# A change to a kernel

A Trainium2 kernel in raw Bass. Each change is traced through the code before it is run; then its result is given, and at the end why.

## The inputs

From the reference program:

~~~python
D_MODEL = 1024
BATCH = 1
SEQ = 512
DEPTH = 1
GRID_W = 64
CTX_LEN = 256
N_MIXERS = 4
EPS = 1e-6
N_MOD = 6
FNET_GROUPS = 4
FNET_GROUP_DIM = D_MODEL // FNET_GROUPS
NA_HEADS = 16
NA_HEAD_DIM = D_MODEL // NA_HEADS
NA_WIN_ROWS = 8
NA_WIN_COLS = 16
SG_CHUNK = 128
SG_GROUPS = 4
SG_DIM = D_MODEL
SG_GROUP_DIM = SG_DIM // SG_GROUPS
ATT_HEADS = 16
ATT_KV_HEADS = 4
ATT_GROUP = ATT_HEADS // ATT_KV_HEADS
ATT_HEAD_DIM = D_MODEL // ATT_HEADS
ATT_Q_BLOCK = 128
ROPE_THETA = 10000.0
FFN_DIM = 2816
FFN_CONV = 3
CONV_WIDTH = D_MODEL
CONV_K = 3
RET_HEADS = 4
RET_QK_DIM = D_MODEL // RET_HEADS
RET_V_DIM = 2 * RET_QK_DIM
RET_QK = RET_HEADS * RET_QK_DIM
RET_V = RET_HEADS * RET_V_DIM
CHUNK = 128
ROPE_BASE = 10000.0
D_FF = -(-8 * D_MODEL // (3 * 256)) * 256
IN_SIZES = (CONV_WIDTH, CONV_WIDTH, CONV_WIDTH, RET_QK, RET_QK, RET_V, RET_V, D_MODEL, D_MODEL)
N_IN = sum(IN_SIZES)
_drawn_inputs = setup_inputs
def setup_inputs(seed=0):
    out = dict(first_inputs(seed))
    for name, value in second_inputs(seed + 1).items():
        if name != "x":
            out[name + "_2"] = value
    return out
def setup_inputs(seed=0):
    import zlib
    import numpy as np
    out = dict(_drawn_inputs(seed))
    spreads = {}
    factors = {'b_mod': 3.503,
     'g_norm_mix': 8.0,
     'g_norm_ffn': 6.199,
     'b_ffn_conv': 21.598,
     'g_ret_2': 3.775}
    for name, (base, spread) in spreads.items():
        noise = np.random.default_rng([zlib.crc32(name.encode()), seed]).standard_normal(out[name].shape)
        drawn = base * np.exp(spread * noise) if base else spread * noise
        out[name] = jnp.asarray(drawn.astype(out[name].dtype))
    for name, factor in factors.items():
        out[name] = (out[name] * factor).astype(out[name].dtype)
    return out
~~~

## The kernel

This version passes the check below. Parts that the changes do not touch are left out, as marked.

~~~python
from contextlib import ExitStack
import numpy as np
import concourse.bass as bass
from concourse import mybir
P = 128
D = 1024
T = 512
KT = D // P
TT = T // P
FF = 2816
FT = FF // P
GROUP = 256
HEADS, QK, V = 4, 256, 512
QT, VT = QK // P, V // P
EPS = 1e-6
PANEL = 8 * P
RAW, SPLIT = 4, 2
MOD_STEPS = 2
MOD_LOADS = KT // MOD_STEPS
MOD_AFTER = {0: 2, 4: 3, 7: 4}
MOD_DIRECT = (2, 2, 0, 0, 0, 0)
PAIR = 2
QUAD = 4
DOWN = FT // 2
REL = T + (TT - 1) * P
FNET = 0
UP = [FNET + KT, 0]
DN = [UP[0] + PAIR * FT, 0]
MIX = DN[0] + 2 * DOWN
GATE = MIX + 3 * KT
HEAD0 = GATE + 2 * KT
HEAD1 = HEAD0 + 2 * QT + VT + KT + VT
HEADP = 2 * QT + VT + VT + VT
ROUT = HEAD1 + (HEADS - 1) * HEADP
WO = ROUT + VT
UP[1] = WO + KT
DN[1] = UP[1] + PAIR * FT
PANELS = DN[1] + 2 * DOWN
XC, GB, GC, WQ, WK, WV, GSW, GA, GR = np.cumsum([0, D, D, D, D, D, 2 * D, 2 * D, D]).tolist()
VECTORS = [("c", KT), ("b_mod", 6 * KT), ("g_norm_mix", KT),
# ... lines 41 to 47 left out
COLS = _n
EARLY = AT["g_norm_ffn"]
S_XR, S_DFT, S_DFTD, S_U = 0, 8, 12, 14
S_CONV, S_RET, S_MERGE, S_Q, S_K, S_V, S_S = 0, 0, 4, 8, 10, 12, 16
# ... lines 52 to 65 left out
def build(nc, t, out):
    F32, F32R = mybir.dt.float32, mybir.dt.float32r
    ALU, ACT = mybir.AluOpType, mybir.ActivationFunctionType
    MUL, ADD, SUB = ALU.mult, ALU.add, ALU.subtract
    ds = bass.ds
    ctx = ExitStack()
    with ctx:
        def sb(name, shape, dt=F32):
            return ctx.enter_context(nc.sbuf_tensor(name, shape, dt))
        def sem(name):
            return ctx.enter_context(nc.semaphore(name))
        res = sb("res", [P, KT, T])
        act_hi, act_lo = sb("act_hi", [P, KT, T], F32R), sb("act_lo", [P, KT, T], F32R)
# ... lines 79 to 87 left out
        mod = sb("mod", [P, 6 * KT])
# ... lines 89 to 93 left out
        ps = ctx.enter_context(nc.psum_tensor("ps", [P, 8, T], F32))
        early = tmp[:, 4, :]
        dec, silu_c, gain_mix, shift_dc, udc = (early[:, EARLY + 8 * i:EARLY + 8 * (i + 1)] for i in range(5))
# ... lines 97 to 102 left out
        tmp_flat = tmp[:, :, :].rearrange("p s t -> p (s t)")
        tmp_wide = tmp[:, 5:7, :].rearrange("p s t -> p (s t)")[:, 0:REL]
        def col(name, i=0):
            return cols[:, ds(i + AT[name] - EARLY, 1)]
        def early_cols(name, i, n):
            return early[:, AT[name] + i:AT[name] + i + n]
        def late_cols(name, n):
            return cols[:, AT[name] - EARLY:AT[name] - EARLY + n]
        def u_tile(m):
            return tmp[:, 0, :] if m == 0 else ps[:, m % 7, :]
        def f32(ap):
            return ap.bitcast(F32)
        def mod_place(c, k):
            if c == 1:
                return k - KT // 2 if k >= KT // 2 else None
            return k if c == 0 else (k + KT // 2) % KT
        def mod_weights(c, k, n=1):
            at = mod_place(c, k)
            return modw_res[:, k:k + n, :] if at is None else modw[:, at:at + n, :]
        def mod_loaded(c, k):
            at = mod_place(c, k)
            if at is None:
                return modw_res_loaded[k // MOD_STEPS], 16
            before = [b for b in range(c) if any(mod_place(b, j) == at for j in range(KT))]
            return modw_loaded[at // MOD_STEPS], 16 * (len(before) + 1)
        def mod_acc(c):
            first = 2 if c in (1, 3) else 5
            return tmp_flat[:, first * T:first * T + D - MOD_DIRECT[c] * P]
        x_loaded = [sem(f"x_loaded{i}") for i in range(TT)]
        early_loaded, dft_loaded, dftd_loaded, cols_loaded, dec_loaded = sem("early_loaded"), sem("dft_loaded"), sem("dftd_loaded"), sem("cols_loaded"), sem("dec_loaded")
        rope_loaded, ident_loaded, xt_loaded, rel_loaded = sem("rope_loaded"), sem("ident_loaded"), sem("xt_loaded"), sem("rel_loaded")
        modw_loaded = [sem(f"modw_loaded{i}") for i in range(MOD_LOADS)]
        modw_res_loaded = [sem(f"modw_res_loaded{i}") for i in range(MOD_LOADS // 2)]
        raw_loaded = [sem(f"raw_loaded{i}") for i in range(RAW)]
        dft_hi_made, dft_split = sem("dft_hi_made"), sem("dft_split")
        hi_made, split_done, panel_used = sem("hi_made"), sem("split_done"), sem("panel_used")
        consts_set = sem("consts_set")
        chain, act_chain = sem("chain"), sem("act_chain")
        silu_c_made, x_squared, x_std, x_rstd = sem("silu_c_made"), sem("x_squared"), sem("x_std"), sem("x_rstd")
        xr_hi_made, xr_made = sem("xr_hi_made"), sem("xr_made")
        lg_exp, lg_made = sem("lg_exp"), sem("lg_made")
        mod_step, mod_direct, mod_summed, u_scale_made, gate2_made = (
            sem(n) for n in ("mod_step", "mod_direct", "mod_summed", "u_scale_made", "gate2_made"))
        res_scaled, sums_ready, o_recip = sem("res_scaled"), sem("sums_ready"), sem("o_recip")
        u_done, u0_copied, u_hi_made, u_made = sem("u_done"), sem("u0_copied"), sem("u_hi_made"), sem("u_made")
        f_ready, f_done, f_q_copied, f_made, f_hi_made = sem("f_ready"), sem("f_done"), sem("f_q_copied"), sem("f_made"), sem("f_hi_made")
        act_ready = sem("act_ready")
        fnet_done, fnet_free = sem("fnet_done"), sem("fnet_free")
        res_squared, squares_added = sem("res_squared"), sem("squares_added")
        norm_summed, norm_std, norm_rstd = sem("norm_summed"), sem("norm_std"), sem("norm_rstd")
        norm_spread, normed, norm_hi_made = sem("norm_spread"), sem("normed"), sem("norm_hi_made")
        up_done, conv_step, silu_made, prod_made, prod_hi_made, wide_ready = (
            [sem(f"{n}{f}") for f in range(2)]
            for n in ("up_done", "conv_step", "silu_made", "prod_made", "prod_hi_made", "wide_ready"))
        dn_done, dn_free = [sem("dn_done0"), sem("dn_done1")], [sem("dn_free0"), sem("dn_free1")]
# ... lines 158 to 175 left out
        def _(sp):
            def view(w, k):
                return w.rearrange("(k p) n -> p k n", k=k)
            w_up = view(t["w_ffn_up"], KT)
            w_in = view(t["w_in_2"], KT)
            w_out_r = t["w_r_out_2"].rearrange("(h k p) n -> p h k n", h=HEADS, k=VT)
            def panel(p, slot, src, blocks, first=False):
                if not first:
                    sp.wait_ge(split_done, p - RAW + 1)
                dst = raw[:, slot, :].rearrange("p (k n) -> p k n", k=blocks)
                sp.dma_start(dst, src).then_inc(raw_loaded[slot], 16)
            def mod_chunk(c):
                for k in range(0, KT, MOD_STEPS):
                    at = mod_place(c, k)
                    if at is None:
                        sp.wait_ge(xr_made, TT)
                        sp.wait_ge(xr_hi_made, TT)
                    before = [(b, j) for b in range(c) for j in range(KT) if at is not None and mod_place(b, j) == at]
                    if before:
                        b, j = before[-1]
                        sp.wait_ge(mod_step, b * KT + j + MOD_STEPS)
                        if MOD_DIRECT[b]:
                            sp.wait_ge(mod_direct, sum(n > 0 for n in MOD_DIRECT[:b + 1]))
                    sp.dma_start(mod_weights(c, k, MOD_STEPS), view(t["w_mod"], KT)[:, k:k + MOD_STEPS, c * D:(c + 1) * D]
                                 ).then_inc(mod_loaded(c, k)[0], 16)
            w_fnet = view(t["w_fnet_out"], KT)
            def fnet_panel(m):
                panel(FNET + m, m % RAW, w_fnet[:, :, m * P:(m + 1) * P], KT, first=m < RAW)
            sp.dma_start(early[:, 0:EARLY], t["columns"][:, 0:EARLY]).then_inc(early_loaded, 16)
            sp.dma_start(raw[:, 0:2, :].rearrange("p s n -> p (s n)").rearrange("p (k n) -> p k n", k=TT),
                         view(t["dft_tokens"], TT)).then_inc(dft_loaded, 16)
            for a in range(TT):
                sp.dma_start(x_tok[:, a, :], t["x"][a * P:(a + 1) * P, :]).then_inc(x_loaded[a], 16)
            mod_chunk(0)
            mod_chunk(1)
            sp.dma_start(raw[:, 2, :].rearrange("p (k n) -> p k n", k=2), view(t["dft_features"], 2)).then_inc(dftd_loaded, 16)
            sp.wait_ge(dft_split, 2)
            fnet_panel(0)
            fnet_panel(1)
            mod_chunk(2)
            sp.dma_start(cols[:, :], t["columns"][:, EARLY:]).then_inc(cols_loaded, 16)
            sp.dma_start(ident[:, :], t["identity"]).then_inc(ident_loaded, 16)
            sp.dma_start(dec, t["decays"]).then_inc(dec_loaded, 16)
            sp.wait_ge(mod_step, KT + KT // 2)
            sp.wait_ge(mod_direct, 2)
            sp.dma_start(res[:, :, :], view(t["x_t"], KT)).then_inc(xt_loaded, 16)
            sp.wait_ge(dft_split, 3)
            fnet_panel(2)
            fnet_panel(3)
            mod_chunk(3)
            fnet_panel(4)
            fnet_panel(5)
            mod_chunk(4)
            fnet_panel(6)
            fnet_panel(7)
            sp.dma_start(rope[:, :, :], t["rope"].rearrange("s p n -> p s n")).then_inc(rope_loaded, 16)
            def up_panels(f, j, u):
                base = UP[f] + PAIR * j
                slot = (UP[f] + PAIR * u) % RAW
                if f == 0:
                    g, v = w_up[:, :, ds(j * P, P)], w_up[:, :, ds(j * P + FF, P)]
                else:
                    g, v = (view(t[n], KT)[:, :, ds(j * P, P)] for n in ("w_ff_gate_2", "w_ff_up_2"))
                panel(base, slot, g, KT)
                panel(base + 1, (slot + 1) % RAW, v, KT)
            def ffn_panels(f, w_down, peel=0):
                for j in range(peel):
                    up_panels(f, j, j % 2)
                if peel:
                    mod_chunk(5)
                with sp.Fori(peel // 2, FT // 2) as i:
                    for u in range(2):
# ... lines 248 to 261 left out
            def rel_table(h):
                if isinstance(h, int):
                    assert h == 0
                else:
                    sp.wait_ge(s_decayed, h * TT)
                sp.dma_start(decay[:, :], t["relative"]).then_inc(rel_loaded, 16)
            def head_projections(h, base, b0):
                for u in range(2 * QT):
                    src = w_in[:, :, ds(h * QK + (WQ, WK)[u // QT] + (u % QT) * P, P)]
                    panel(base + u, (b0 + u) % RAW, src, KT)
                for u in range(VT):
                    src = w_in[:, 2 * u:2 * u + 2, ds(h * V + WV, V)]
                    panel(base + 2 * QT + u, (b0 + u) % RAW, src, 2)
            def head_gate(h, base, b0):
                for u in range(VT):
                    panel(base + u, (b0 + u) % RAW, w_in[:, :, ds(h * V + GSW + u * P, P)], KT)
            def ret_out(h, base, b0):
                for u in range(VT):
                    if isinstance(h, int):
                        src = w_out_r[:, h, :, 2 * u * P:2 * (u + 1) * P]
                    else:
                        src = w_out_r[:, ds(h, 1), :, 2 * u * P:2 * (u + 1) * P].rearrange("p h k n -> p (h k) n")
                    panel(base + u, (b0 + u) % RAW, src, VT)
# ... lines 285 to 302 left out
            for m in range(KT):
                sp.wait_ge(out_made, m + 1)
                sp.dma_start(out[m * P:(m + 1) * P, :], gates[:, m, :]).then_inc(out_stored, 16)
            sp.wait_ge(out_stored, 16 * KT)
        @block.gpsimd
        def _(pool):
# ... lines 309 to 312 left out
            for n, (slots, s0) in enumerate((((0, 1), S_DFT), ((1, 2), S_DFT + 2), ((2, 3), S_DFTD))):
# ... lines 314 to 319 left out
                nc.gpsimd.tensor_tensor(dst_lo, src, f32(dst_hi), SUB).then_inc(dft_split, 1)
            def split(p, slot, two, loads, first=False):
                pool.wait_ge(raw_loaded[slot], loads)
                if not first:
                    pool.wait_ge(panel_used, p - SPLIT + 1)
                nc.gpsimd.tensor_tensor(w_hi[:, two, 0:1], raw[:, slot, 0:1], zero[:, :], ADD)
                nc.gpsimd.tensor_scalar(w_hi[:, two, 1:], raw[:, slot, 1:], 1.0, 0.0, MUL, ADD).then_inc(hi_made, 1)
                pool.wait_ge(hi_made, p + 1)
                nc.gpsimd.tensor_tensor(w_lo[:, two, :], raw[:, slot, :], f32(w_hi[:, two, :]), SUB).then_inc(split_done, 1)
            for p in range(RAW):
                split(p, p, p % SPLIT, 16, first=p < SPLIT)
                if p == SPLIT - 1:
                    for m in range(KT):
                        pool.wait_ge(f_hi_made, m + 1)
                        nc.gpsimd.tensor_tensor(act_lo[:, m, :], tmp[:, 1 + 2 * (m % 2), :], f32(act_hi[:, m, :]), SUB
                                                ).then_inc(f_ready, 1)
            with pool.Fori(1, PANELS // RAW) as i:
                for u in range(RAW):
                    split(i * RAW + u, u, u % SPLIT, i * 16 + 16)
        @block.tensor
        def _(pe):
            mm = nc.tensor.matmul
            def product(o, w, wl, a, al, start, stop, opens=False):
                ins = mm(o, w, a, start=start, stop=False)
                if opens:
                    ins.then_inc(panel_used, 1)
                mm(o, wl, a, start=False, stop=False)
                return mm(o, w, al, start=False, stop=stop)
            def w_block(two, b, n=P):
                return w_hi[:, two, b * n:(b + 1) * n], w_lo[:, two, b * n:(b + 1) * n]
            def tile(o, p, two, a_hi, a_lo, ready=None, k=KT, part=0, parts=1):
                if part == 0:
                    pe.wait_ge(split_done, p + 1)
                for b in range(k):
                    if ready:
                        pe.wait_ge(ready[0], ready[1] + b + 1)
                    ins = product(o, *w_block(two, parts * b + part), a_hi[:, b, :], a_lo[:, b, :], b == 0, b == k - 1,
                                  opens=not (isinstance(p, int) and p == 0) and part == 0 and b == 0)
                return ins
            def dft_tokens(tiles):
                for k in range(TT):
                    if tiles[0] == 0:
                        pe.wait_ge(xr_made, k + 1)
                    for m in tiles:
                        ins = product(ps[:, m % 7, :], xr_hi[:, k, m * P:(m + 1) * P], xr_lo[:, k, m * P:(m + 1) * P],
                                      wide_hi[:, S_DFT + k, :], wide_lo[:, S_DFT + k, :], k == 0, k == TT - 1)
                        if k == TT - 1:
                            ins.then_inc(u_done, 1)
            def mod_blocks(c):
                for k in range(0, KT, MOD_STEPS):
                    pe.wait_ge(*mod_loaded(c, k))
                for u in range(KT - MOD_DIRECT[c], KT):
                    for k in range(KT):
                        ins = mm(ps[:, 7, c * KT + u:c * KT + u + 1], mod_weights(c, k)[:, 0, u * P:(u + 1) * P],
                                 silu_c[:, k:k + 1], start=k == 0, stop=k == KT - 1)
                ins.then_inc(mod_direct, 1)
            def mod_sums(c):
                pe.wait_ge(mod_step, KT * (c + 1))
                for u in range(KT - MOD_DIRECT[c]):
                    ins = mm(ps[:, 7, c * KT + u:c * KT + u + 1], mod_acc(c)[:, u * P:(u + 1) * P], ones[:, 0:1],
                             start=True, stop=True)
                ins.then_inc(mod_summed, 1)
            pe.wait_ge(dft_split, 2)
            pe.wait_ge(consts_set, 3)
            dft_tokens(range(4))
            dft_tokens([4])
            pe.wait_ge(silu_c_made, 1)
            mod_blocks(0)
            dft_tokens([5])
            dft_tokens([6])
            mod_sums(0)
            pe.wait_ge(u0_copied, 1)
            dft_tokens([7])
            mod_blocks(1)
            mod_sums(1)
            pe.wait_ge(dft_split, 3)
            half = T // 2
            for m in range(KT):
                if m < 3:
                    pe.wait_ge(u_made, 2 * m + 3)
                else:
                    pe.wait_ge(f_made, 3 * (m - 2))
                pe.wait_ge(u_made, m // 2 * 2 + 2)
                g, e = m // 2, m % 2
                for part, (c0, n) in enumerate(((0, half + 2), (half, half))):
                    for k in range(2):
                        sl = slice(part * GROUP + e * P, part * GROUP + (e + 1) * P)
                        ins = product(ps[:, 1 + 2 * (m % 3) + part, 0:n], wide_hi[:, S_DFTD + k, sl], wide_lo[:, S_DFTD + k, sl],
                                      wide_hi[:, S_U + 2 * g + k, c0:c0 + n], wide_lo[:, S_U + 2 * g + k, c0:c0 + n],
                                      k == 0, k == 1)
                ins.then_inc(f_done, 1)
            pe.wait_ge(f_made, 3 * KT)
            for m in range(KT):
                if m >= 4:
                    pe.wait_ge(fnet_free, m - 3)
                tile(ps[:, m % 4, :], FNET + m, m % 2, act_hi, act_lo, (f_ready, 0) if m == 0 else None
                     ).then_inc(fnet_done, 1)
                if m in MOD_AFTER:
                    mod_sums(MOD_AFTER[m])
            def norm(n, sums, spreads, bank_sum, banks, s_in, n_in, s_sum, s_rstd, n_rstd, s_out):
                pe.wait_ge(s_in, n_in)
                for i, sq in enumerate(sums):
                    for a in range(TT):
                        ins = mm(ps[:, bank_sum, TT * i + a:TT * i + a + 1], sq[:, a * P:(a + 1) * P], ones[:, 0:1],
                                 start=True, stop=True)
                ins.then_inc(s_sum, 1)
                pe.wait_ge(s_rstd, n_rstd)
                for i, diag in enumerate(spreads):
                    for a in range(TT):
                        ins = mm(ps[:, banks[i], a * P:(a + 1) * P], ones[:, :], diag[:, a * P:(a + 1) * P],
                                 start=True, stop=True)
                ins.then_inc(s_out, 1)
            def ffn_up(f, act_base):
                def pair(j, u, first=False):
                    if not first:
                        pe.wait_ge(prod_made[f], j - 1)
                    for s in range(PAIR):
                        tile(ps[:, 2 * u + s, :], j * PAIR + UP[f] + s, s, act_hi, act_lo,
                             (act_ready, act_base) if first and u + s == 0 else None).then_inc(up_done[f], 1)
                for j in range(2):
                    pair(j, j, first=True)
                with pe.Fori(1, FT // 2) as i:
                    for u in range(2):
                        pair(i * 2 + u, u)
            def down_panel(f, q, k, two, p, order, start=False, stop=False, a0=None):
                pe.wait_ge(split_done, p + 1)
                if q == 0:
                    pe.wait_ge(wide_ready[f], k * 2 + 2)
                for n, (o, c) in enumerate(order):
                    a_hi, a_lo = (w[:, k * 2 + c, :] for w in (wide_hi, wide_lo))
                    ins = product(ps[:, 4 * q + o, :], *w_block(two, c * QUAD + o), a_hi, a_lo, start and c == 0, stop and c == 1,
                                  opens=n == 0)
                    if stop and c == 1:
                        ins.then_inc(dn_done[f], 1)
            def ffn_down(f):
                pe.wait_ge(prod_made[f], FT)
                by_c = [(o, c) for c in range(2) for o in range(QUAD)]
                by_o = [(o, c) for o in range(QUAD) for c in range(2)]
                for q in range(2):
                    p = DN[f] + q * DOWN
                    if f == 0 and q == 1:
                        mod_sums(5)
                        pe.wait_ge(gate2_made, 1)
                    down_panel(f, q, 0, p % 2, p, by_c, start=True)
                    with pe.Fori(0, (DOWN - 3) // 2) as i:
                        for u in range(2):
                            down_panel(f, q, i * 2 + u + 1, (p + 1 + u) % 2, i * 2 + p + 1 + u, by_c)
                    down_panel(f, q, DOWN - 2, (p + DOWN - 2) % 2, p + DOWN - 2, by_c)
                    down_panel(f, q, DOWN - 1, (p + DOWN - 1) % 2, p + DOWN - 1, by_o, stop=True)
            norm(0, [tmp[:, 0, :]], [tmp[:, 2, :]], 4, [5], squares_added, KT - 1, norm_summed, norm_rstd, 1, norm_spread)
            ffn_up(0, 0)
            ffn_down(0)
            norm(1, [tmp[:, 0, :], tmp[:, 1, :]], [tmp[:, 3, :], tmp[:, 4, :]], 0, [1, 2],
                 squares_added, 2 * (KT - 1), norm_summed, norm_rstd, 2, norm_spread)
            def conv_tiles(j, u, first=False):
                if not first:
                    pe.wait_ge(mix_free, j - 1)
                for s in range(3):
                    tile(ps[:, (3 + 3 * u + s) % 8, :], j * 3 + MIX + s, (u + s) % 2, act_hi, act_lo,
                         (act_ready, KT) if first and u + s == 0 else None).then_inc(mix_done, 1)
            for j in range(2):
                conv_tiles(j, j, first=True)
            with pe.Fori(1, KT // 2) as i:
                for u in range(2):
                    conv_tiles(i * 2 + u, u)
            pe.wait_ge(mix_free, KT - 1)
            for g in range(4):
                tile(ps[:, 1 + g, :], GATE + g, g % 2, act_hi, act_lo).then_inc(gate_done, 1)
            with pe.Fori(1, 2 * KT // 4) as i:
                for u in range(4):
                    pe.wait_ge(gate_free, i * 4 + u - 3)
                    tile(ps[:, 1 + u, :], i * 4 + GATE + u, u % 2, act_hi, act_lo).then_inc(gate_done, 1)
            pe.wait_ge(mix_free, KT)
            pe.wait_ge(gate_free, 2 * KT)
            def head_projections(h, base):
                for u in range(2 * QT):
                    if u == 2 * QT - 1 and not isinstance(h, int):
                        pe.wait_ge(ret_made, h * VT)
                    tile(ps[:, u, :], base + u, u % 2, act_hi, act_lo).then_inc(qk_done, 1)
                for u in range(VT):
                    p = base + 2 * QT + u
# ... lines 501 to 509 left out
            def scores(h):
                pe.wait_ge(rot_ready, h * 2 * QT + 2 * QT)
                for a in range(TT):
                    sl = slice(a * P, (a + 1) * P)
                    for k in range(QT):
                        ins = product(ps[:, a, :], wide_hi[:, S_K + k, sl], wide_lo[:, S_K + k, sl],
                                      wide_hi[:, S_Q + k, :], wide_lo[:, S_Q + k, :], k == 0, k == QT - 1)
                    ins.then_inc(s_done, 1)
            def attend(h):
                pe.wait_ge(v_ready, h * TT + TT)
                for e in range(VT):
                    sl = slice(e * P, (e + 1) * P)
                    for k in range(TT):
                        if e == 0:
                            pe.wait_ge(s_ready, h * TT + k + 1)
                        ins = product(ps[:, 4 + e, :], wide_hi[:, S_V + k, sl], wide_lo[:, S_V + k, sl],
                                      wide_hi[:, S_S + k, :], wide_lo[:, S_S + k, :], k == 0, k == TT - 1)
                    ins.then_inc(o_done, 1)
            def head_gate(h, base):
                pe.wait_ge(mid_free, h * KT + KT)
                for e in range(VT):
                    if e >= 2:
                        pe.wait_ge(gsw_silu, h * VT + e - 1)
                    tile(ps[:, e % 2, :], base + e, e % 2, act_hi, act_lo).then_inc(gsw_done, 1)
                    if e == 0:
                        pe.wait_ge(o_added, h * (VT - 1) + VT - 1)
# ... lines 536 to 561 left out
            for m in range(KT):
# ... lines 563 to 566 left out
                tile(ps[:, m % 4, :], HEAD0 + 2 * QT + VT + m, m % 2, wide_hi[:, S_CONV:S_CONV + KT, :],
                     wide_lo[:, S_CONV:S_CONV + KT, :], (mix_ready, 0) if m == 0 else None).then_inc(mid_done, 1)
            attend(0)
            head_gate(0, HEAD1 - VT)
# ... lines 571 to 579 left out
            for m in range(KT):
                if m >= 4:
                    pe.wait_ge(wo_free, m - 3)
                tile(ps[:, 4 + m % 4, :], WO + m, m % 2, wide_hi[:, S_MERGE:S_MERGE + KT, :], wide_lo[:, S_MERGE:S_MERGE + KT, :],
                     (merge_ready, 0) if m == 0 else None).then_inc(wo_done, 1)
            norm(2, [tmp[:, 0, :]], [tmp[:, 2, :]], 4, [5], squares_added, 3 * (KT - 1), norm_summed, norm_rstd, 3, norm_spread)
            ffn_up(1, 2 * KT)
# ... lines 587 to 589 left out
        def _(act):
            do = nc.scalar.activation
            def hi_of(dst, src, made, **how):
                do(dst, src, ACT.Identity, **how).then_inc(made, 1)
            act.wait_ge(early_loaded, 16)
            do(silu_c, early_cols("c", 0, KT), ACT.Silu).then_inc(silu_c_made, 1)
            act.wait_ge(consts_set, 3)
            do(small[:, 6, 0:1], eps[:, :], ACT.Sqrt)
            def x_squares(a):
                act.wait_ge(x_loaded[a], 16)
                if a:
                    act.wait_ge(x_squared, a)
                do(tmp[:, 0:2, :].rearrange("p s t -> p (s t)"), x_tok[:, a, :], ACT.Square,
                   accum_out=small[:, 0, a:a + 1]).then_inc(x_squared, 1)
                act.wait_ge(x_squared, a + 1)
                do(small[:, 1, a:a + 1], small[:, 0, a:a + 1], ACT.Sqrt, scale=1.0 / D, bias=eps[:, :]).then_inc(x_std, 1)
            def x_hi(a):
                act.wait_ge(x_rstd, a + 1)
                hi_of(xr_hi[:, a, :], x_tok[:, a, :], xr_hi_made, scale=small[:, 2, a:a + 1])
# ... lines 609 to 617 left out
            do(tmp[:, 0, :], ps[:, 0, :], ACT.Identity).then_inc(u0_copied, 1)
            act.wait_ge(u_scale_made, 3)
            do(wide_hi[:, S_U:S_U + KT, 0:1], udc.rearrange("p (k o) -> p k o", o=1), ACT.Identity)
            for m in range(KT):
                hi_of(wide_hi[:, S_U + m, 1:T], u_tile(m)[:, 1:T], u_hi_made, scale=gain_mix[:, m:m + 1])
            def f_hi(m):
                act.wait_ge(f_made, 3 * (m + 1))
                hi_of(act_hi[:, m, :], tmp[:, 1 + 2 * (m % 2), :], f_hi_made)
# ... lines 626 to 637 left out
            def squares(n, free, two=False):
                do(small[:, 6, 0:1], eps[:, :], ACT.Sqrt)
                for m in range(KT):
                    act.wait_ge(free, m + 1)
                    if m >= 2:
                        act.wait_ge(squares_added, n * (KT - 1) + m - 1)
                    if two:
                        do(tmp[:, 1 if m == 0 else 3, :], res[:, m, :], ACT.Square, scale=col("g_final", m))
                    do(tmp[:, 0 if m == 0 else 2 if two else 1, :], res[:, m, :], ACT.Square).then_inc(res_squared, 1)
            def norm_hi(n, shift=False):
                act.wait_ge(norm_summed, n + 1)
                bank = (4, 0, 4, 0)[n]
                do(small[:, 0, :], ps[:, bank, 0:TT], ACT.Sqrt, scale=1.0 / D, bias=eps[:, :]).then_inc(norm_std, 1)
                if n == 1:
                    act.wait_ge(sums_ready, 1)
                    do(small[:, 3, :], small[:, 2, :], ACT.Sqrt, scale=1.0 / D, bias=eps[:, :]).then_inc(norm_std, 1)
                if n < 3:
                    for k in range(KT):
                        act.wait_ge(normed, n * KT + k + 1)
                        hi_of(act_hi[:, k, :], tmp[:, 5 + k % 2, :], norm_hi_made,
                              **({"bias": mod[:, 3 * KT + k:3 * KT + k + 1]} if shift else {}))
            def ffn_gate(f):
                def pair(j, u):
                    if f == 0:
                        act.wait_ge(conv_step[f], j * 3 + 3)
                        do(tmp[:, 1, :], tmp[:, 0, :], ACT.Silu).then_inc(silu_made[f], 1)
                    else:
                        act.wait_ge(up_done[f], j * 2 + 1)
                        do(tmp[:, 1, :], ps[:, 2 * u, :], ACT.Silu).then_inc(silu_made[f], 1)
                    act.wait_ge(prod_made[f], j + 1)
                    do(wide_hi[:, j, :], tmp[:, 2, :], ACT.Identity
                       ).then_inc(prod_hi_made[f], 1)
# ... lines 670 to 712 left out
                def gate(e):
                    act.wait_ge(gsw_done, h * VT + e + 1)
                    do(tmp[:, e, :], ps[:, e % 2, :], ACT.Silu).then_inc(gsw_silu, 1)
                def ret_hi(e):
                    act.wait_ge(ret_made, h * VT + e + 1)
                    hi_of(wide_hi[:, S_RET + e, :], tmp[:, e, :], ret_hi_made)
# ... lines 719 to 740 left out
        def _(dve):
            tt, ts, stt = nc.vector.tensor_tensor, nc.vector.tensor_scalar, nc.vector.scalar_tensor_tensor
            links = [0]
            def link(ins):
                links[0] += 1
                ins.then_inc(chain, 1)
                dve.wait_ge(chain, links[0])
            def lo_of(dst, src, hi, made, ready, n):
                dve.wait_ge(made, n)
                tt(dst, src, f32(hi), SUB).then_inc(ready, 1)
            def x_rstds(a):
                dve.wait_ge(x_std, a + 1)
                nc.vector.reciprocal(small[:, 2, a:a + 1], small[:, 1, a:a + 1]).then_inc(x_rstd, 1)
            def x_lo(a):
                dve.wait_ge(x_rstd, a + 1)
                dve.wait_ge(xr_hi_made, a + 1)
                stt(out=xr_lo[:, a, :], in0=x_tok[:, a, :], scalar=small[:, 2, a:a + 1], in1=f32(xr_hi[:, a, :]),
                    op0=MUL, op1=SUB).then_inc(xr_made, 1)
            x_rstds(0)
            x_lo(0)
            x_rstds(1)
            x_rstds(2)
            x_lo(1)
            x_rstds(3)
            x_lo(2)
            x_lo(3)
            def mod_chunk(c):
                if c == 2:
                    dve.wait_ge(mod_summed, 1)
                acc = mod_acc(c)
                for k in range(KT):
                    w = mod_weights(c, k)[:, 0, 0:D - MOD_DIRECT[c] * P]
                    if k % MOD_STEPS == 0:
                        dve.wait_ge(*mod_loaded(c, k))
                    if k == 0:
                        ts(acc, w, silu_c[:, 0:1], None, MUL).then_inc(mod_step, 1)
                    else:
                        dve.wait_ge(mod_step, KT * c + k)
                        stt(out=acc, in0=w, scalar=silu_c[:, k:k + 1], in1=acc, op0=MUL, op1=ADD).then_inc(mod_step, 1)
            def mod_columns(c0, c1):
                s = slice(c0 * KT, c1 * KT)
                b = early_cols("b_mod", c0 * KT, (c1 - c0) * KT)
                dve.wait_ge(mod_summed, c1)
                return tt(mod[:, s], ps[:, 7, s], b, ADD)
            dve.wait_ge(silu_c_made, 1)
            mod_chunk(0)
            mod_chunk(1)
            link(mod_columns(0, 2))
            stt(out=gain_mix, in0=mod[:, KT:2 * KT], scalar=1.0, in1=early_cols("g_norm_mix", 0, KT),
                op0=ADD, op1=MUL).then_inc(u_scale_made, 1)
            ts(shift_dc, mod[:, 0:KT], float(T), None, MUL).then_inc(u_scale_made, 1)
            dve.wait_ge(u_scale_made, 2)
            dve.wait_ge(u_done, KT)
            dve.wait_ge(u0_copied, 1)
            nc.vector.tensor_copy(udc[:, 0:1], tmp[:, 0, 0:1])
            nc.vector.tensor_copy(udc[:, 1:7].rearrange("p (k o) -> p k o", o=1), ps[:, 1:7, 0:1])
            link(nc.vector.tensor_copy(udc[:, 7:8], ps[:, 0, 0:1]))
            link(tt(udc, udc, gain_mix, MUL))
            tt(udc, udc, shift_dc, ADD).then_inc(u_scale_made, 1)
            for m in range(KT):
                dve.wait_ge(u_hi_made, m + 1)
                if m == 0:
                    dve.wait_ge(u_scale_made, 3)
                    tt(wide_lo[:, S_U:S_U + KT, 0:1], udc.rearrange("p (k o) -> p k o", o=1), f32(wide_hi[:, S_U:S_U + KT, 0:1]), SUB)
                stt(out=wide_lo[:, S_U + m, 1:T], in0=u_tile(m)[:, 1:T], scalar=gain_mix[:, m:m + 1],
                    in1=f32(wide_hi[:, S_U + m, 1:T]), op0=MUL, op1=SUB).then_inc(u_made, 1)
            half = T // 2
            for m in range(KT):
                even, odd, f = ps[:, 1 + 2 * (m % 3), :], tmp[:, 2 * (m % 2), :], tmp[:, 1 + 2 * (m % 2), :]
                if m >= 2:
                    dve.wait_ge(f_ready, m - 1)
                dve.wait_ge(f_q_copied, m + 1)
                tt(f[:, 1:half], even[:, 1:half], odd[:, 1:half], SUB).then_inc(f_made, 1)
                tt(f[:, T - 1:half:-1], even[:, 1:half], odd[:, 1:half], ADD).then_inc(f_made, 1)
                nc.vector.tensor_copy(f[:, 0:half + 1:half], even[:, 0:half + 1:half]).then_inc(f_made, 1)
            mod_chunk(2)
            link(mod_columns(2, 3))
            dve.wait_ge(cols_loaded, 16)
            link(tt(gain_12[:, :], late_cols("g_final", KT), late_cols("g_mix_2", KT), MUL))
            def add_squares(n, m, two=False):
                if m:
                    dve.wait_ge(res_squared, n * KT + m + 1)
                    if two:
                        tt(tmp[:, 1, :], tmp[:, 1, :], tmp[:, 3, :], ADD)
                    tt(tmp[:, 0, :], tmp[:, 0, :], tmp[:, 2 if two else 1, :], ADD).then_inc(squares_added, 1)
                    dve.wait_ge(squares_added, n * (KT - 1) + m)
            dve.wait_ge(xt_loaded, 16)
            for m in range(KT):
                dve.wait_ge(fnet_done, m + 1)
                stt(out=res[:, m, :], in0=ps[:, m % 4, :], scalar=mod[:, 2 * KT + m:2 * KT + m + 1], in1=res[:, m, :],
                    op0=MUL, op1=ADD).then_inc(fnet_free, 1)
                if m == 0:
                    dve.wait_ge(f_ready, KT)
                    mod_chunk(3)
                if m == 2:
                    mod_chunk(4)
                if m:
                    add_squares(0, m - 1)
            add_squares(0, KT - 1)
            link(mod_columns(3, 5))
            link(stt(out=gain_ffn[:, :], in0=mod[:, 4 * KT:5 * KT], scalar=1.0,
                     in1=late_cols("g_norm_ffn", KT), op0=ADD, op1=MUL))
            def diag(dst, rstd, done=None):
                for a in range(TT):
                    ins = ts(dst[:, a * P:(a + 1) * P], ident[:, :], rstd[:, a:a + 1], None, MUL)
                return ins.then_inc(done, 1) if done else ins
            dve.wait_ge(ident_loaded, 16)
            def norm(n, gain, shift=False):
                dve.wait_ge(norm_std, n + 1 + (n > 1))
                if n:
                    dve.wait_ge(norm_rstd, n)
                link(nc.vector.reciprocal(small[:, 1, :], small[:, 0, :]))
                if n == 1:
                    link(tt(small[:, 4, :], small[:, 1, :], small[:, 1, :], MUL))
                    tt(small[:, 2, :], small[:, 4, :], ps[:, 0, TT:2 * TT], MUL).then_inc(sums_ready, 1)
                    dve.wait_ge(norm_std, 3)
                    link(nc.vector.reciprocal(small[:, 5, :], small[:, 3, :]))
                    link(tt(small[:, 6, :], small[:, 5, :], small[:, 1, :], MUL))
                    diag(tmp[:, 3, :], small[:, 6, :])
                    diag(tmp[:, 4, :], small[:, 1, :], norm_rstd)
                else:
                    diag(tmp[:, 2, :], small[:, 1, :], norm_rstd)
                dve.wait_ge(norm_spread, n + 1)
                spread = ps[:, (5, 1, 5, 1)[n], :]
                for k in range(KT + 1):
                    if k < KT:
                        dst = tmp[:, 5 + k % 2, :] if n < 3 else gates[:, k, :]
                        if n < 3 and k >= 2:
                            dve.wait_ge(act_ready, n * KT + k - 1)
                        stt(out=dst, in0=res[:, k, :], scalar=gain(k), in1=spread, op0=MUL, op1=MUL
                            ).then_inc(normed if n < 3 else out_made, 1)
                    if k == 0 or n == 3:
                        continue
                    k -= 1
                    dve.wait_ge(norm_hi_made, n * KT + k + 1)
                    hi = f32(act_hi[:, k, :])
                    if shift:
                        stt(out=act_lo[:, k, :], in0=tmp[:, 5 + k % 2, :], scalar=mod[:, 3 * KT + k:3 * KT + k + 1], in1=hi,
                            op0=ADD, op1=SUB).then_inc(act_ready, 1)
                    else:
                        tt(act_lo[:, k, :], tmp[:, 5 + k % 2, :], hi, SUB).then_inc(act_ready, 1)
            def ffn_product(f):
                def pair(j, u):
                    dve.wait_ge(up_done[f], j * 2 + 2 - (f == 0))
                    if f == 0:
                        g = ps[:, 2 * u, :]
                        w = [col("w_ffn_conv", j + FT * i) for i in range(3)]
                        c = tmp[:, 0, :]
                        ts(c, g, w[1], col("b_ffn_conv", j), MUL, ADD).then_inc(conv_step[f], 1)
                        dve.wait_ge(conv_step[f], j * 3 + 1)
                        stt(out=c[:, 1:T], in0=g[:, 0:T - 1], scalar=w[0], in1=c[:, 1:T], op0=MUL, op1=ADD).then_inc(conv_step[f], 1)
                        dve.wait_ge(conv_step[f], j * 3 + 2)
                        stt(out=c[:, 0:T - 1], in0=g[:, 1:T], scalar=w[2], in1=c[:, 0:T - 1], op0=MUL, op1=ADD).then_inc(conv_step[f], 1)
                        dve.wait_ge(up_done[f], j * 2 + 2)
                    dve.wait_ge(silu_made[f], j + 1)
                    tt(tmp[:, 2, :], ps[:, 2 * u + 1, :], tmp[:, 1, :], MUL).then_inc(prod_made[f], 1)
                    hi, lo = (w[:, j, :] for w in (wide_hi, wide_lo))
                    lo_of(lo, tmp[:, 2, :], hi, prod_hi_made[f], wide_ready[f], j + 1)
                    dve.wait_ge(wide_ready[f], j + 1)
                with dve.Fori(0, FT // 2) as i:
                    for u in range(2):
                        pair(i * 2 + u, u)
            norm(0, lambda k: gain_ffn[:, k:k + 1], shift=True)
            ffn_product(0)
            mod_chunk(5)
            mod_columns(5, 6).then_inc(gate2_made, 1)
            dve.wait_ge(gate2_made, 1)
            dve.wait_ge(lg_exp, 1)
            u, s, s2, p = (lgt[:, i, :] for i in (1, 2, 3, 4))
            link(ts(s, u, 2.0, None, ADD))
            link(nc.vector.reciprocal(s2, s))
            link(tt(s, u, s2, MUL))
            link(tt(s2, s, s, MUL))
            link(ts(p, s2, 1.0 / 17, None, MUL))
            for n in (15, 13, 11, 9, 7, 5, 3):
                link(stt(out=p, in0=p, scalar=1.0 / n, in1=s2, op0=ADD, op1=MUL))
            link(stt(out=p, in0=p, scalar=1.0, in1=s, op0=ADD, op1=MUL))
            link(ts(s, dec, 0.0, None, ALU.min))
            link(stt(out=lg[:, :], in0=p, scalar=-2.0, in1=s, op0=MUL, op1=ADD))
            link(ts(lg[:, HEADS:], lg[:, HEADS:], -1.0, None, MUL))
            for m in range(KT):
                dve.wait_ge(dn_done[0], m + 1)
                stt(out=res[:, m, :], in0=ps[:, m, :], scalar=mod[:, 5 * KT + m:5 * KT + m + 1], in1=res[:, m, :],
                    op0=MUL, op1=ADD).then_inc(dn_free[0], 1)
                if m:
                    add_squares(1, m - 1, two=True)
            add_squares(1, KT - 1, two=True)
            norm(1, lambda k: gain_12[:, k:k + 1])
            for k in range(KT):
                stt(out=res[:, k, :], in0=res[:, k, :], scalar=col("g_final", k), in1=ps[:, 2, :], op0=MUL, op1=MUL
                    ).then_inc(res_scaled, 1)
            with dve.Fori(0, KT // 2) as i:
                for u in range(2):
# ... lines 934 to 940 left out
                    dve.wait_ge(mix_step, j * 4 + 1)
                    ts(c, g, w[1], None, MUL).then_inc(mix_step, 1)
                    dve.wait_ge(mix_step, j * 4 + 2)
                    stt(out=c[:, 1:T], in0=g[:, 0:T - 1], scalar=w[0], in1=c[:, 1:T], op0=MUL, op1=ADD).then_inc(mix_step, 1)
                    dve.wait_ge(mix_step, j * 4 + 3)
                    stt(out=c[:, 0:T - 1], in0=g[:, 1:T], scalar=w[2], in1=c[:, 0:T - 1], op0=MUL, op1=ADD).then_inc(mix_step, 1)
                    dve.wait_ge(mix_step, j * 4 + 4)
                    tt(tmp[:, 3, :], gb, c, MUL).then_inc(mix_free, 1)
# ... lines 949 to 1008 left out
                def gated(e):
                    dve.wait_ge(gsw_silu, h * VT + e + 1)
                    stt(out=tmp[:, e, :], in0=ps[:, 4 + e, :], scalar=col("g_ret_2", h * VT + e), in1=tmp[:, e, :],
                        op0=MUL, op1=MUL).then_inc(o_gated, 1)
                def scaled(e):
                    dve.wait_ge(o_spread, h + 1)
                    dve.wait_ge(o_gated, h * VT + e + 1)
                    tt(tmp[:, e, :], tmp[:, e, :], ps[:, 3, :], MUL).then_inc(ret_made, 1)
                def ret_lo(e):
                    lo_of(wide_lo[:, S_RET + e, :], tmp[:, e, :], wide_hi[:, S_RET + e, :], ret_hi_made, ret_ready, h * VT + e + 1)
# ... lines 1019 to 1030 left out
            def merge(h, last=False):
                dve.wait_ge(ret_ready, h * VT + VT)
                dve.wait_ge(s_ready, h * TT + (TT if last else 2 * TT))
                for m in range(KT):
                    if m >= 2:
                        dve.wait_ge(mid_added, h * KT + m - 1)
                    dve.wait_ge(mid_done, (h + 1) * KT + m + 1)
                    tt(tmp[:, m % 2, :], ps[:, m % 4, :], gates[:, KT + m, :], MUL).then_inc(mid_free, 1)
                    dve.wait_ge(mid_free, (h + 1) * KT + m + 1)
                    tt(gates[:, m, :], gates[:, m, :], tmp[:, m % 2, :], ADD).then_inc(mid_added, 1)
                    if last:
                        lo_of(wide_lo[:, S_MERGE + m, :], gates[:, m, :], wide_hi[:, S_MERGE + m, :], merge_hi_made, merge_ready, m + 1)
# ... lines 1043 to 1050 left out
            for m in range(KT):
                dve.wait_ge(wo_done, m + 1)
                tt(res[:, m, :], ps[:, 4 + m % 4, :], res[:, m, :], ADD).then_inc(wo_free, 1)
                if m:
                    add_squares(2, m - 1)
# ... lines 1056 to 1058 left out
            for m in range(KT):
                dve.wait_ge(dn_done[1], m + 1)
                tt(res[:, m, :], ps[:, m, :], res[:, m, :], ADD).then_inc(dn_free[1], 1)
                if m:
                    add_squares(3, m - 1)
            add_squares(3, KT - 1)
            norm(3, lambda k: col("g_final_2", k))
def kernel(**inputs):
# ... lines 1067 to 1080 left out
    t = {n: nc.dram_tensor(f"in_{n}", v.shape, F32, kind="ExternalInput").ap() for n, v in arrays.items()}
    out = nc.dram_tensor("out", (D, T), F32, kind="ExternalOutput").ap()
# ... lines 1083 to 1086 left out
~~~

## The check

Each version is built for the chip and then run in the instruction-level simulator with its race detector on. The run must end, and the outputs must be finite and agree with the reference within bounds. A version can fail by a data race, a semaphore race, a deadlock, NaN or inf, wrong values, a read of memory that it has not written, or a refusal by the build. The simulator fills memory that was never written with NaN and refuses most reads of bytes that still belong to an earlier tile.

## Change 1, to the kernel above

~~~diff
--- before.py
+++ after.py
@@ -17,8 +17,7 @@
 RAW, SPLIT = 4, 2
 MOD_STEPS = 2
 MOD_LOADS = KT // MOD_STEPS
-MOD_AFTER = {0: 2, 4: 3, 7: 4}
-MOD_DIRECT = (2, 2, 0, 0, 0, 0)
+MOD_AFTER = {2: 2, 4: 3, 7: 4}
 PAIR = 2
 QUAD = 4
 DOWN = FT // 2
@@ -127,7 +126,7 @@
             return modw_loaded[at // MOD_STEPS], 16 * (len(before) + 1)
         def mod_acc(c):
             first = 2 if c in (1, 3) else 5
-            return tmp_flat[:, first * T:first * T + D - MOD_DIRECT[c] * P]
+            return tmp_flat[:, first * T:first * T + D]
         x_loaded = [sem(f"x_loaded{i}") for i in range(TT)]
         early_loaded, dft_loaded, dftd_loaded, cols_loaded, dec_loaded = sem("early_loaded"), sem("dft_loaded"), sem("dftd_loaded"), sem("cols_loaded"), sem("dec_loaded")
         rope_loaded, ident_loaded, xt_loaded, rel_loaded = sem("rope_loaded"), sem("ident_loaded"), sem("xt_loaded"), sem("rel_loaded")
@@ -141,8 +140,8 @@
         silu_c_made, x_squared, x_std, x_rstd = sem("silu_c_made"), sem("x_squared"), sem("x_std"), sem("x_rstd")
         xr_hi_made, xr_made = sem("xr_hi_made"), sem("xr_made")
         lg_exp, lg_made = sem("lg_exp"), sem("lg_made")
-        mod_step, mod_direct, mod_summed, u_scale_made, gate2_made = (
-            sem(n) for n in ("mod_step", "mod_direct", "mod_summed", "u_scale_made", "gate2_made"))
+        mod_step, mod_summed, u_scale_made, gate2_made = (
+            sem(n) for n in ("mod_step", "mod_summed", "u_scale_made", "gate2_made"))
         res_scaled, sums_ready, o_recip = sem("res_scaled"), sem("sums_ready"), sem("o_recip")
         u_done, u0_copied, u_hi_made, u_made = sem("u_done"), sem("u0_copied"), sem("u_hi_made"), sem("u_made")
         f_ready, f_done, f_q_copied, f_made, f_hi_made = sem("f_ready"), sem("f_done"), sem("f_q_copied"), sem("f_made"), sem("f_hi_made")
@@ -194,8 +193,6 @@
                     if before:
                         b, j = before[-1]
                         sp.wait_ge(mod_step, b * KT + j + MOD_STEPS)
-                        if MOD_DIRECT[b]:
-                            sp.wait_ge(mod_direct, sum(n > 0 for n in MOD_DIRECT[:b + 1]))
                     sp.dma_start(mod_weights(c, k, MOD_STEPS), view(t["w_mod"], KT)[:, k:k + MOD_STEPS, c * D:(c + 1) * D]
                                  ).then_inc(mod_loaded(c, k)[0], 16)
             w_fnet = view(t["w_fnet_out"], KT)
@@ -217,7 +214,6 @@
             sp.dma_start(ident[:, :], t["identity"]).then_inc(ident_loaded, 16)
             sp.dma_start(dec, t["decays"]).then_inc(dec_loaded, 16)
             sp.wait_ge(mod_step, KT + KT // 2)
-            sp.wait_ge(mod_direct, 2)
             sp.dma_start(res[:, :, :], view(t["x_t"], KT)).then_inc(xt_loaded, 16)
             sp.wait_ge(dft_split, 3)
             fnet_panel(2)
@@ -365,17 +361,9 @@
                                       wide_hi[:, S_DFT + k, :], wide_lo[:, S_DFT + k, :], k == 0, k == TT - 1)
                         if k == TT - 1:
                             ins.then_inc(u_done, 1)
-            def mod_blocks(c):
-                for k in range(0, KT, MOD_STEPS):
-                    pe.wait_ge(*mod_loaded(c, k))
-                for u in range(KT - MOD_DIRECT[c], KT):
-                    for k in range(KT):
-                        ins = mm(ps[:, 7, c * KT + u:c * KT + u + 1], mod_weights(c, k)[:, 0, u * P:(u + 1) * P],
-                                 silu_c[:, k:k + 1], start=k == 0, stop=k == KT - 1)
-                ins.then_inc(mod_direct, 1)
             def mod_sums(c):
                 pe.wait_ge(mod_step, KT * (c + 1))
-                for u in range(KT - MOD_DIRECT[c]):
+                for u in range(KT):
                     ins = mm(ps[:, 7, c * KT + u:c * KT + u + 1], mod_acc(c)[:, u * P:(u + 1) * P], ones[:, 0:1],
                              start=True, stop=True)
                 ins.then_inc(mod_summed, 1)
@@ -383,14 +371,11 @@
             pe.wait_ge(consts_set, 3)
             dft_tokens(range(4))
             dft_tokens([4])
-            pe.wait_ge(silu_c_made, 1)
-            mod_blocks(0)
             dft_tokens([5])
             dft_tokens([6])
             mod_sums(0)
             pe.wait_ge(u0_copied, 1)
             dft_tokens([7])
-            mod_blocks(1)
             mod_sums(1)
             pe.wait_ge(dft_split, 3)
             half = T // 2
@@ -410,9 +395,9 @@
                 ins.then_inc(f_done, 1)
             pe.wait_ge(f_made, 3 * KT)
             for m in range(KT):
-                if m >= 4:
-                    pe.wait_ge(fnet_free, m - 3)
-                tile(ps[:, m % 4, :], FNET + m, m % 2, act_hi, act_lo, (f_ready, 0) if m == 0 else None
+                if m == 7:
+                    pe.wait_ge(fnet_free, 1)
+                tile(ps[:, m % 7, :], FNET + m, m % 2, act_hi, act_lo, (f_ready, 0) if m == 0 else None
                      ).then_inc(fnet_done, 1)
                 if m in MOD_AFTER:
                     mod_sums(MOD_AFTER[m])
@@ -769,7 +754,7 @@
                     dve.wait_ge(mod_summed, 1)
                 acc = mod_acc(c)
                 for k in range(KT):
-                    w = mod_weights(c, k)[:, 0, 0:D - MOD_DIRECT[c] * P]
+                    w = mod_weights(c, k)[:, 0, 0:D]
                     if k % MOD_STEPS == 0:
                         dve.wait_ge(*mod_loaded(c, k))
                     if k == 0:
@@ -814,6 +799,8 @@
                 tt(f[:, T - 1:half:-1], even[:, 1:half], odd[:, 1:half], ADD).then_inc(f_made, 1)
                 nc.vector.tensor_copy(f[:, 0:half + 1:half], even[:, 0:half + 1:half]).then_inc(f_made, 1)
             mod_chunk(2)
+            dve.wait_ge(f_ready, KT)
+            mod_chunk(3)
             link(mod_columns(2, 3))
             dve.wait_ge(cols_loaded, 16)
             link(tt(gain_12[:, :], late_cols("g_final", KT), late_cols("g_mix_2", KT), MUL))
@@ -827,15 +814,12 @@
             dve.wait_ge(xt_loaded, 16)
             for m in range(KT):
                 dve.wait_ge(fnet_done, m + 1)
-                stt(out=res[:, m, :], in0=ps[:, m % 4, :], scalar=mod[:, 2 * KT + m:2 * KT + m + 1], in1=res[:, m, :],
+                stt(out=res[:, m, :], in0=ps[:, m % 7, :], scalar=mod[:, 2 * KT + m:2 * KT + m + 1], in1=res[:, m, :],
                     op0=MUL, op1=ADD).then_inc(fnet_free, 1)
-                if m == 0:
-                    dve.wait_ge(f_ready, KT)
-                    mod_chunk(3)
+                if m:
+                    add_squares(0, m - 1)
                 if m == 2:
                     mod_chunk(4)
-                if m:
-                    add_squares(0, m - 1)
             add_squares(0, KT - 1)
             link(mod_columns(3, 5))
             link(stt(out=gain_ffn[:, :], in0=mod[:, 4 * KT:5 * KT], scalar=1.0,
~~~

### Trace

1. Hunks in order:
- `MOD_AFTER` key 0 becomes 2, and `MOD_DIRECT` goes.
- `mod_acc` is full width (two tmp slots) for every c.
- Semaphore `mod_direct` goes.
- SP loses its two kinds of `mod_direct` wait.
- `mod_blocks` and its calls go, with PE's wait on `silu_c_made`. `mod_sums` covers 8 columns.
- The fnet tiles use bank m%7, with one wait `fnet_free >= 1` at m=7.
- DVE weight slices are full width.
- `mod_chunk(3)` moves ahead of `link(mod_columns(2, 3))`, with its `f_ready` wait.
- The fnet drain reads m%7, and `mod_chunk(4)` follows `add_squares(0, 1)`.

2. Are all names gone together? `mod_direct`, `mod_blocks` and `MOD_DIRECT` have no remaining use in the printed lines. PE reads `silu_c` nowhere else printed, so its wait on `silu_c_made` had only `mod_blocks` to serve.

3. Wider accumulators. c=0 now fills tmp slots 5 and 6; c=1 fills slots 2 and 3; slot 4 (`early`) stays clear. Only the last 256 columns of slots 6 and 3 are new. ACT's x squares use slots 0:2. For c=1, `mod_sums(1)` reads slots 2 and 3 before PE issues the feature-DFT tiles, and DVE passes `mod_columns(0, 2)` (`mod_summed >= 2`) before writing f into slot 3. c=2 rewrites slots 5 and 6 after `mod_summed >= 1`. The aliases of `x_tok` and `modw` lie in left-out lines and are not guessed.

4. Column coverage. `mod_sums(c)` writes u=0..7 with `start=True, stop=True`, so all columns 8c..8c+7 of bank 7 are written. `w` is `[:, 0, 0:D]`, 1024 elements against an accumulator of 1024.

5. Weight reuse with the waits removed. For c=2, k=0, place 4 was last used by b=0, j=4: SP waits `mod_step >= 6`. DVE is now the only reader, so `mod_step` covers it. The `res` load waits `mod_step >= 12`, which covers chunk 1's k=0..3, the only ones in `modw_res`.

6. Could moving chunk 3 deadlock? SP issues its loads after `dft_split >= 3` and panels 2 and 3, which are `first=True`. Its last wait is `mod_step >= 24`, supplied by chunk 2. `f_ready >= 8` comes from Pool after splits 0 and 1 and depends on `f_hi_made`. PE does tiles 0..2, then `mod_sums(2)` at `mod_step >= 24`, giving `mod_summed = 3`, which releases DVE's `mod_columns(2, 3)`. At m=4 `mod_step >= 32` is reached. Chunk 4 follows the m=2 drain (`fnet_done >= 3`), and PE needs `mod_step >= 40` only after tile 7, whose own wait is `fnet_free >= 1`. Its loads follow panels 4 and 5, which need `split_done` 1 and 2. No cycle.

7. Fnet banks. Tiles 0..6 take banks 0..6 and tile 7 takes bank 0. `f_made >= 24` means DVE has finished with the even source banks, and each f followed `f_q_copied`, so ACT's copies are behind it as well. Bank 0 last held u tile 7, read before `u_made` reached 8, which precedes f. At m=7, `fnet_free >= 1` means drain 0 has read bank 0. Norm 0 writes banks 4 and 5 only after `squares_added >= 7`, after all drains.

8. Chunk 3's target, slots 2 and 3. Pool's and ACT's reads of slot 3 end before `f_ready = 8`. PE reads the slots in `mod_sums(3)`. Norm 0's diag writes slot 2 after `mod_columns(3, 5)`, at `mod_summed >= 5`. Chunk 4 rewrites slots 5 and 6 after DVE passed `mod_summed >= 3`, so `mod_sums(2)` has finished reading them.

9. The squares. At m=2, `add_squares(0, 1)` waits `res_squared >= 2`; ACT's second square needs `fnet_free >= 2`, already given. Slots 0 and 1 were released by `f_ready = 8` before the first `fnet_free`.

10. Bank 7, DVE read against PE write. DVE's order is now chunk 2, chunk 3 (`mod_step` 25..32), then `mod_columns(2, 3)`, which reads `ps[:, 7, 16:24]`. PE's order is `mod_sums(2)` at m=2, tiles 3 and 4, then `mod_sums(3)`, writing `ps[:, 7, 24:32]` after `mod_step >= 32`. What makes that write follow the read? Formerly there were two lines: chunk 3 came after the linked `mod_columns`, so `mod_step = 32` implied the read was complete, and tile 4 waited for `fnet_free >= 1`. Now `mod_step = 32` fires before the read is issued, and the `fnet_free` wait occurs only at m=7.

11. Another route? Tile 4 waits `split_done >= 5`. Pool's split 4 waits panel 4's load, `panel_used` and `hi_made`. SP issues panel 4 after chunk 3's loads, whose last wait is `mod_step >= 24`. None of these depends on DVE past step 24. The read and the write therefore have no order between them. The columns differ, but the bank and all four quadrants are the same. The Trainium skill's PSUM page says a TensorE write and a VectorE read of one bank and quadrant at once collide even on disjoint columns, and that guards must be by bank and quadrant rather than by address.

12. How likely is overlap in time? Panel 4 queues behind chunk 3's 4 MiB, then needs a split, then tile 4's 24 matmuls. DVE needs only `mod_summed >= 3` after step 32. The read will usually finish first; only a detector that asks for ordering by bank objects. The later pair, `mod_sums(4)` against the same read, is ordered by `mod_step >= 40`.

13. Weighing. Coverage, weight reuse, fnet banks and progress close. The missing order on bank 7 between `mod_columns(2, 3)` and `mod_sums(3)` is the one fault found. No bytes overlap, so values would stay right if the engines miss each other; a detector working by bytes or by actual overlap would let it through. The forecast is a PSUM bank race, with substantial doubt.

Verdict before the run: it fails with a data race (chance of passing: 45 in 100).

### Result

The version failed with a data race.

~~~text
PsumBankConflict: PSUM bank conflict (core 0): PE WRITE(ps) and the earlier DVE READ(ps) both use PSUM bank 7, partitions 0-31, and nothing orders them: the earlier instruction is DVE instruction #82 and engine PE is only synchronized with DVE instructions through #81.
Prior Instruction I-5407 : DVE TensorTensor wait:S[mod_summed]>=3 out=[dt.float32@mod_set+16:[[48, 128], [1, 8]]] in=[dt.float32@ps_set+3600:[[4096, 128], [1, 8]], dt.float32@tmp_set+2072:[[3584, 128], [1, 8]]] op=AluOpType.add  update:S[chain]++1
Current Instruction I-1174 :  PE Matmult wait:S[mod_step]>=32 out=[dt.float32@ps_set+3608:[[4096, 128], [1, 1]]] in=[dt.float32@ones_set:[[128, 128], [1, 1]], dt.float32@tmp_set+1024:[[3584, 128], [1, 128]]] start_tensor_calc=True stop_tensor_calc=True tile_size=(128, 128) tile_position=(0, 0) 
~~~

## Why change 1 failed

Another version passed the same check. Against the failing version (the hunks that bear on the fault; 3 others are left out):

~~~diff
--- before.py
+++ after.py
@@ -140,8 +140,8 @@
         silu_c_made, x_squared, x_std, x_rstd = sem("silu_c_made"), sem("x_squared"), sem("x_std"), sem("x_rstd")
         xr_hi_made, xr_made = sem("xr_hi_made"), sem("xr_made")
         lg_exp, lg_made = sem("lg_exp"), sem("lg_made")
-        mod_step, mod_summed, u_scale_made, gate2_made = (
-            sem(n) for n in ("mod_step", "mod_summed", "u_scale_made", "gate2_made"))
+        mod_step, mod_summed, mod_read, u_scale_made = (
+            sem(n) for n in ("mod_step", "mod_summed", "mod_read", "u_scale_made"))
         res_scaled, sums_ready, o_recip = sem("res_scaled"), sem("sums_ready"), sem("o_recip")
         u_done, u0_copied, u_hi_made, u_made = sem("u_done"), sem("u0_copied"), sem("u_hi_made"), sem("u_made")
         f_ready, f_done, f_q_copied, f_made, f_hi_made = sem("f_ready"), sem("f_done"), sem("f_q_copied"), sem("f_made"), sem("f_hi_made")
@@ -363,6 +363,8 @@
                             ins.then_inc(u_done, 1)
             def mod_sums(c):
                 pe.wait_ge(mod_step, KT * (c + 1))
+                if c in (2, 3, 5):
+                    pe.wait_ge(mod_read, {2: 1, 3: 2, 5: 3}[c])
                 for u in range(KT):
                     ins = mm(ps[:, 7, c * KT + u:c * KT + u + 1], mod_acc(c)[:, u * P:(u + 1) * P], ones[:, 0:1],
                              start=True, stop=True)
@@ -766,11 +768,12 @@
                 s = slice(c0 * KT, c1 * KT)
                 b = early_cols("b_mod", c0 * KT, (c1 - c0) * KT)
                 dve.wait_ge(mod_summed, c1)
-                return tt(mod[:, s], ps[:, 7, s], b, ADD)
+                tt(mod[:, s], ps[:, 7, s], b, ADD).then_inc(mod_read, 1)
+                dve.wait_ge(mod_read, {2: 1, 3: 2, 5: 3, 6: 4}[c1])
             dve.wait_ge(silu_c_made, 1)
             mod_chunk(0)
             mod_chunk(1)
-            link(mod_columns(0, 2))
+            mod_columns(0, 2)
             stt(out=gain_mix, in0=mod[:, KT:2 * KT], scalar=1.0, in1=early_cols("g_norm_mix", 0, KT),
                 op0=ADD, op1=MUL).then_inc(u_scale_made, 1)
             ts(shift_dc, mod[:, 0:KT], float(T), None, MUL).then_inc(u_scale_made, 1)
@@ -801,7 +804,7 @@
             mod_chunk(2)
             dve.wait_ge(f_ready, KT)
             mod_chunk(3)
-            link(mod_columns(2, 3))
+            mod_columns(2, 3)
             dve.wait_ge(cols_loaded, 16)
             link(tt(gain_12[:, :], late_cols("g_final", KT), late_cols("g_mix_2", KT), MUL))
             def add_squares(n, m, two=False):
~~~

`mod_columns(2, 3)` reads `ps[:, 7, 16:24]` (message offset 3600 = 7·512 + 16). `mod_sums(3)` writes `ps[:, 7, c * KT + u]` from column 24 (offset 3608): other bytes, same bank. The change places `mod_chunk(3)` before that read. DVE's increment to `mod_step` 32 therefore precedes the read, and PE's `pe.wait_ge(mod_step, KT * (c + 1))` orders PE only behind DVE #81, while the read is #82.

In the passing kernel, chunk 3 came after `link(mod_columns(2, 3))`, so step 32 implied that the read was complete. Tile 4's `fnet_free` wait ordered it too. That wait now stands only at m = 7, after `mod_sums(3)`.

The repair gives the read `.then_inc(mod_read, 1)` and makes `mod_sums(3)` wait for `mod_read` 2. `mod_columns(0, 2)` supplies 1 and `mod_columns(2, 3)` supplies 2, so the write follows the completed read. This is a cure. DVE's own wait on `mod_read` replaces `link`.

The deciding rule is in both the message and the Trainium skill's PSUM page: a TensorE write and a VectorE read of one bank and quadrant need an order, even on disjoint columns. On a chip an overlap raises `PSUM_COLLISION` and can corrupt the read. Whether these two would overlap in time was not run.

The trace in hindsight. Step 10 decided it, and step 11 closed the other route through `split_done`. The columns 16:24 and 24:32, the `mod_step` range 25..32 and the lost `fnet_free` order all recount correctly. 

Step 12's "The read will usually finish first" is a timing guess that no run shows. Step 7's claim about ACT's copies behind `f_q_copied` rests on left-out ACT lines, and step 3 leaves the aliases of `x_tok` and `modw` open.

The result settles the doubt in step 13: the checker asks for order by bank and partitions, not by bytes. The near version keeps the new fnet banks, the full-width accumulators and the early chunk 3, and it passed the check. The trace named no second fault.

To carry over. When a DVE block that increments a counter is moved ahead of a PSUM read, check whether PE's wait on that counter still implies the read is complete before PE writes the same bank, even in other columns. List also the bank-free waits removed in the same change, since one of them may have been the second order.
